# Four-layer encoder with LRU, banded attention, short-convolution mixers and FFNs

A Trainium2 kernel in raw Bass, and a series of changes to it. Each change is traced through the code, then its result is given.

Weight blocks of 128 by 2048 stream through the three slots of `raw`; outside the LRU mixers Act rounds each into `w_hi`, DVE prepares the low part, and PE multiplies high and low parts into the PSUM tensors `up` and `down`. The layers are LRU, attention, short convolution and LRU, each followed by a gated FFN, and many buffers are laid with `over` on the bytes of `h_hi`, `h_lo`, `act_hi` and `act_lo`. In attention, Act fetches position-bias runs and spreads them into `bands`, Pool masks them with `affine_select`, DVE adds them to the scores and takes the maximum, and Act, DVE and PE finish the softmax and the value product. Between blocks, DVE accumulates the modulation blocks through `prepare` or `ada_behind`, and Pool sums them through `behind`. Only explicit semaphores order the engines; `block_used` counts the blocks that PE has finished.

## The inputs

The reference program's inputs, by name, type and shape:

~~~text
x: float32 [1, 256, 1024]
c: float32 [1, 1024]
ada_w: float32 [4, 1024, 6144]
ada_b: float32 [4, 6144]
norm_g: float32 [4, 4, 1024]
ffn_w_gu: float32 [4, 1024, 5632]
ffn_w_down: float32 [4, 2816, 1024]
lru_w_in: float32 [2, 1024, 2048]
lru_conv_w: float32 [2, 4, 1024]
lru_conv_b: float32 [2, 1024]
lru_gate_w: float32 [2, 2, 2, 8, 128, 128]
lru_gate_b: float32 [2, 2, 2, 1024]
lru_lambda: float32 [2, 2, 1024]
lru_w_out: float32 [2, 1024, 1024]
na_w_qkv: float32 [1, 1024, 3072]
na_rpb: float32 [1, 16, 15, 31]
na_w_o: float32 [1, 1024, 1024]
sc_w_in: float32 [1, 1024, 3072]
sc_conv_w: float32 [1, 3, 1024]
sc_w_out: float32 [1, 1024, 1024]
~~~

## The kernel

This version passes the check below. Parts that the changes do not touch are left out, as marked.

~~~python
import concourse.bass as bass
import numpy as np
from concourse import mybir
from concourse.alu_op_type import AluOpType as ALU
from contextlib import ExitStack
P = 128
D_MODEL, SEQ, DEPTH = 1024, 256, 4
KC = D_MODEL // P
TT = SEQ // P
HALF = 512
FFN_HIDDEN = 2816
FC = FFN_HIDDEN // P
EPS = 1e-6
ROOT_MEAN = D_MODEL ** -0.5
LRU_C = 8.0
HEADS, HEAD_DIM = 16, 64
GRID_W, ROWS = 64, 4
RPB_ROWS, RPB_COLS = 15, 31
BAND = 6
BAND_RUN = (BAND - 1) * RPB_COLS + GRID_W
NEG = -1e30
BLOCK = 2048
SLOTS = 3
LRU, ATTENTION, SHORT_CONV = 0, 1, 2
GROUP = KC // 2
KINDS = [i % 3 for i in range(DEPTH)]
MIX_UP = {LRU: 8, ATTENTION: 8, SHORT_CONV: 12}
MIX_MID = {LRU: 2, ATTENTION: 4, SHORT_CONV: 0}
OUT_BLOCKS = D_MODEL // (2 * P)
FFN_DOWN = FC // 2
ADA_COLS = 384
ADA_BLOCKS = DEPTH * 6 * D_MODEL // ADA_COLS
ADA_HEAD = 2 * D_MODEL // ADA_COLS
def _layout():
    layers, b, q, act, split_norms = [], 0, 0, 0, 0
    for i, kind in enumerate(KINDS):
        mix = dict(b=b, q=q, act=act, split_norms=split_norms, up=MIX_UP[kind], mid=MIX_MID[kind])
        mix["out"] = b + mix["up"] + mix["mid"]
        b, q = mix["out"] + OUT_BLOCKS, q + mix["up"]
        if kind != LRU:
# ... lines 41 to 48 left out
LAYERS, BLOCKS = _layout()
ROUNDS = BLOCKS // SLOTS
def lru_block(mix, n):
    return mix["b"] + n + n // GROUP
def lru_gates(mix, g):
    return mix["b"] + (GROUP + 1) * g + GROUP
def plain(b):
    return any(kind == LRU and mix["b"] <= b < mix["end"] for kind, mix, _ in LAYERS)
# ... lines 57 to 60 left out
EARLY_AT = (0, 1, 2, 3, 5, 6, 7, 8, 12)
EARLY = 8
EARLY_SLOTS = 4
# ... lines 64 to 68 left out
COL_C = 0
COL_ADA_B = COL_C + KC
COL_NORM = COL_ADA_B + DEPTH * 6 * KC
COL_LRU = COL_NORM + DEPTH * 2 * KC
LRU_COLS = (4 + 1 + 4 + 2) * KC
N_LRU = KINDS.count(LRU)
COL_SC = COL_LRU + N_LRU * LRU_COLS
COLS = COL_SC + 3 * KC
def encoder(nc, stream, ada, cols, x_in, norm_g, ada_b, rpb, out):
    f32, f32r, bf16 = mybir.dt.float32, mybir.dt.float32r, mybir.dt.bfloat16
    ACT = mybir.ActivationFunctionType
    ctx = ExitStack()
    with ctx:
        def sb(name, shape, dtype=f32):
            return ctx.enter_context(nc.sbuf_tensor(name, shape, dtype))
        def sem(name):
            return ctx.enter_context(nc.semaphore(name))
        base = -(-nc.sbuf_base // 32) * 32
        h_hi = sb("h_hi", [P, KC, SEQ], f32r)
        h_lo = sb("h_lo", [P, KC, SEQ], f32r)
        act_hi = sb("act_hi", [P, FC, SEQ], f32r)
        act_lo = sb("act_lo", [P, FC, SEQ], f32r)
        chunk = SEQ * 4
        at_h_lo, at_act_hi = base + KC * chunk, base + 2 * KC * chunk
        at_act_lo = at_act_hi + FC * chunk
        def over(name, shape, offset):
            return nc.alloc_sbuf_tensor_at(name, shape, f32, offset=offset)
        h_plain = over("h_plain", [P, KC, SEQ], base)
        wide = [P, 2, GROUP, SEQ]
        lru_r = [over("lru_r0", wide, at_act_hi + KC * chunk), over("lru_r1", wide, base)]
        lru_i = [over("lru_i0", wide, at_act_lo + KC * chunk), over("lru_i1", wide, at_h_lo)]
        lru_a1 = over("lru_a1", wide, at_act_hi + KC * chunk)
        both_acts = over("both_acts", [P, 2, FC, SEQ], at_act_hi)
        lru_sq = both_acts[:, :, 2 * KC:2 * KC + GROUP, :]
        bands = [over("band0", [P, HEADS // 2, BAND, GRID_W], at_act_hi + KC * chunk),
                 over("band1", [P, HEADS // 2, BAND, GRID_W], at_act_lo + KC * chunk)]
        band_runs = [over("band_run0", [P, HEADS // 2, BAND_RUN], at_act_hi),
                     over("band_run1", [P, HEADS // 2, BAND_RUN], at_act_lo)]
        probs = over("probs", [P, 4, TT, SEQ], base)
        probs_t = over("probs_t", [P, 4, TT, SEQ], at_h_lo)
        ada_head = [over(f"ada_head{i}", [P, KC, ADA_COLS], base + i * KC * ADA_COLS * 4)
                    for i in range(ADA_HEAD)]
        at_w_hi = base + (2 * KC + 2 * FC) * chunk + SLOTS * BLOCK * 4
        ada_early = [over(f"ada_early{i}", [P, KC, ADA_COLS],
                          at_w_hi + i // 2 * SLOTS * BLOCK * 4 + i % 2 * KC * ADA_COLS * 4)
                     for i in range(EARLY_SLOTS)]
        raw = sb("raw", [P, SLOTS, BLOCK])
# ... lines 116 to 152 left out
        up = ctx.enter_context(nc.psum_tensor("up", [P, 4, HALF], f32))
        down = ctx.enter_context(nc.psum_tensor("down", [P, TT, 2, HALF], f32))
        mod_dram = nc.dram_tensor("mod_scratch", [ADA_BLOCKS, ADA_COLS], f32)
        mod_rows = mod_dram.ap().rearrange("a (o c) -> a o c", o=1)
        raw_in = [sem(f"raw_in{s}") for s in range(SLOTS)]
        hi_ready, lo_ready, block_used = sem("hi_ready"), sem("lo_ready"), sem("block_used")
        cols_in, x_loaded = sem("cols_in"), sem("x_loaded")
        ada_in, ada_head_in = sem("ada_in"), [sem(f"ada_head_in{i}") for i in range(ADA_HEAD + 1)]
        ada_early_in = [sem(f"ada_early_in{i}") for i in range(EARLY_SLOTS)]
        head_step, head_ready = sem("head_step"), sem("head_ready")
        acc_step, acc_ready, acc_free = sem("acc_step"), sem("acc_ready"), sem("acc_free")
        mod_out, mod_row_in, rows_in = sem("mod_out"), sem("mod_row_in"), sem("rows_in")
        mod_t_done, mod_col_step, mod_col_ready = sem("mod_t_done"), sem("mod_col_step"), sem("mod_col_ready")
        sum_turn = sem("sum_turn")
        gate_sum_ready, gate_row_ready = sem("gate_sum_ready"), sem("gate_row_ready")
        ident_ready, consts_ready, c_ready = sem("ident_ready"), sem("consts_ready"), sem("c_ready")
        soft_exp, soft_step = sem("soft_exp"), sem("soft_step")
        sq_m_ready, sq_x_ready = sem("sq_m_ready"), sem("sq_x_ready")
        part_ready, rs_m_ready, rs_x_ready = sem("part_ready"), sem("rs_m_ready"), sem("rs_x_ready")
        delta_ready, x_ready, xn_ready, xn_act_ready = (
            sem("delta_ready"), sem("x_ready"), sem("xn_ready"), sem("xn_act_ready"))
        xt_done, h_ready, h_hi_ready, h_lo_even, h_lo_odd = (
            sem("xt_done"), sem("h_ready"), sem("h_hi_ready"), sem("h_lo_even"), sem("h_lo_odd"))
        up_free, down_done = sem("up_free"), sem("down_done")
        side_ready = sem("side_ready")
        prod_ready, act_hi_ready, act_lo_ready = sem("prod_ready"), sem("act_hi_ready"), sem("act_lo_ready")
        conv_ready, conv_step = sem("conv_ready"), sem("conv_step")
        gates_done, gates_free, y_ready, ix_ready = sem("gates_done"), sem("gates_free"), sem("y_ready"), sem("ix_ready")
        scans_done = sem("scans_done")
        decay_ready, w_ready, root_ready, vector_step = sem("decay_ready"), sem("w_ready"), sem("root_ready"), sem("vector_step")
        q_ready, v_done, v_ready, band_spread, band_ready = sem("q_ready"), sem("v_done"), sem("v_ready"), sem("band_spread"), sem("band_ready")
        band_in = [sem(f"band_in{half}") for half in range(2)]
        scores_done, score_ready, neg_ready, exp_ready = sem("scores_done"), sem("score_ready"), sem("neg_ready"), sem("exp_ready")
        inv_ready, probs_ready, pt_done, pt_ready, pv_done = sem("inv_ready"), sem("probs_ready"), sem("pt_done"), sem("pt_ready"), sem("pv_done")
        stored = sem("stored")
        block = ctx.enter_context(nc.Block())
        def wait(eng, s, value):
            if not isinstance(value, int) or value > 0:
                eng.wait_ge(s, value)
        def each_block(eng, first, n, body):
            b, end = first, first + n
            while b < end and (b % SLOTS or b < SLOTS):
                body(b, b % SLOTS, b // SLOTS)
                b += 1
            rounds = (end - b) // SLOTS
            if rounds > 1:
                with eng.Fori(b // SLOTS, b // SLOTS + rounds) as r:
                    for s in range(SLOTS):
                        body(r * SLOTS + s, s, r)
                b += rounds * SLOTS
            while b < end:
                body(b, b % SLOTS, b // SLOTS)
                b += 1
        def straight(eng, first, n, body):
            for b in range(first, first + n):
                body(b, b % SLOTS, b // SLOTS)
        def quarters():
            for n in range(4):
# ... lines 211 to 281 left out
        def _(pe):
# ... lines 283 to 321 left out
            def up_phase(norms, b0, n, free, q0):
                def body(b, s, r):
                    pe.wait_ge(lo_ready, splits(b, lrus[0]))
                    first = isinstance(b, int) and b == b0
                    if isinstance(b, int):
                        wait(pe, free, q0 + max(b - b0 - 2, 0))
                    else:
                        pe.wait_ge(free, b + (q0 - b0 - 2))
                    for k in range(KC):
                        if first:
                            pe.wait_ge((h_lo_even, h_lo_odd)[k % 2], KC // 2 * norms + k // 2 + 1)
                        for o in range(2):
                            c0 = (2 * k + o) * P
                            last = three(up[:, s, o * SEQ:(o + 1) * SEQ], s, (h_hi, h_lo), k,
                                         slice(c0, c0 + P), slice(0, SEQ), True,
                                         start=k == 0 and o == 0, stop=k == KC - 1, check=True)
                    last.then_inc(block_used, 1)
# ... lines 339 to 357 left out
            def lru(v, mix, li):
                def loaded(b):
                    pe.wait_ge(raw_in[b % SLOTS], 16 * (b // SLOTS + 1))
                for n in range(KC):
                    b = lru_block(mix, n)
                    loaded(b)
                    wait(pe, up_free, mix["q"] + sum(lru_block(mix, m) <= b - SLOTS for m in range(KC)))
                    for k in range(KC):
                        if n == 0:
                            pe.wait_ge(h_ready, KC * v + k + 1)
                        for o in range(2):
                            c0 = (2 * k + o) * P
                            last = nc.tensor.matmul(up[:, b % SLOTS, o * SEQ:(o + 1) * SEQ],
                                                    raw[:, b % SLOTS, c0:c0 + P], h_plain[:, k, :],
                                                    start=k == 0 and o == 0, stop=k == KC - 1, skip_group_check=True)
                    last.then_inc(block_used, 1)
                    if n % GROUP == GROUP - 1:
                        gates(mix, li, n // GROUP, loaded)
                pe.wait_ge(gates_free, 2 * KC * (li + 1))
                for j in range(OUT_BLOCKS):
                    b = mix["out"] + j
                    loaded(b)
                    pe.wait_ge(prod_ready, mix["prod"] + 2 * j + 2)
                    for t in range(TT):
                        for h in range(2):
                            for kk in range(2):
                                c0 = kk * D_MODEL + h * HALF
                                last = nc.tensor.matmul(down[:, t, h, :], feat_b[:, 2 * j + kk, t * P:(t + 1) * P],
                                                        raw[:, b % SLOTS, c0:c0 + HALF],
                                                        start=j == 0 and kk == 0, stop=j == OUT_BLOCKS - 1 and kk == 1)
                            if j == OUT_BLOCKS - 1 and (t, h) != (TT - 1, 1):
                                last.then_inc(down_done, 1)
                    last.then_inc(block_used, 1)
# ... lines 391 to 405 left out
            def attention(mix):
                def scores(h):
                    p0, n = HEAD_DIM * (h % 2), h // 2
                    if h == 0:
                        pe.wait_ge(up_free, mix["q"] + mix["up"])
                    wait(pe, score_ready, TT * (h - 1))
                    for t in range(TT):
                        last = nc.tensor.matmul(up[:, h % 2, t * SEQ:(t + 1) * SEQ],
                                                feat_a[p0:p0 + HEAD_DIM, n, t * P:(t + 1) * P],
                                                feat_b[p0:p0 + HEAD_DIM, n, :],
                                                start=True, stop=True)
                    last.then_inc(scores_done, 1)
                def transpose_probs(h):
                    pe.wait_ge(probs_ready, TT * (h + 1))
                    wait(pe, pt_ready, h - 1)
                    for t in range(TT):
                        for kt in range(TT):
                            last = nc.tensor.transpose(
                                up[:, 2 + h % 2, kt * SEQ + t * P:kt * SEQ + (t + 1) * P],
                                probs[:, h % 4, t, kt * P:(kt + 1) * P], ident[:, :])
                    last.then_inc(pt_done, 1)
                def mix_values(h):
                    p0, n = HEAD_DIM * (h % 2), h // 2
                    pe.wait_ge(pt_ready, h + 1)
                    if n >= 4 and h % 2 == 0:
                        pe.wait_ge(act_lo_ready, mix["act"] + n - 3)
                    for kt in range(TT):
                        last = nc.tensor.matmul(down[p0:p0 + HEAD_DIM, (n % 4) // 2, n % 2, 0:SEQ],
                                                values[:, kt, h * HEAD_DIM:(h + 1) * HEAD_DIM],
                                                probs_t[:, h % 4, kt, :],
                                                start=kt == 0, stop=kt == TT - 1)
                    last.then_inc(pv_done, 1)
                pe.wait_ge(v_ready, 4)
                for h in range(HEADS + 3):
                    if h < HEADS:
                        scores(h)
                    if 2 <= h <= HEADS + 1:
                        transpose_probs(h - 2)
                    if h >= 3:
                        mix_values(h - 3)
                pe.wait_ge(act_lo_ready, mix["act"] + KC)
# ... lines 447 to 474 left out
        def _(act):
            def round_block(b, s, r):
                if isinstance(b, int) and (b >= BLOCKS or plain(b)):
                    return
                act.wait_ge(raw_in[s], r * 16 + 16)
                wait(act, block_used, b - SLOTS + 1)
                nc.scalar.activation(w_hi[:, s, :], raw[:, s, :], ACT.Copy).then_inc(hi_ready, 1)
            def squares_m(u):
                for n, t, h, cs in quarters():
# ... lines 484 to 509 left out
            def ffn_up(ffn):
                def body(b, s, r):
                    j = b - ffn["b"]
                    act.wait_ge(block_used, b + 1)
                    nc.scalar.activation(side[:, s, :], up[:, s, 0:SEQ], ACT.Silu).then_inc(side_ready, 1)
                    round_block(b + SLOTS, s, r + 1)
                    act.wait_ge(prod_ready, j + ffn["prod"] + 1)
                    nc.scalar.activation(act_hi[:, j, :], prod[:, s, :], ACT.Copy).then_inc(act_hi_ready, 1)
                each_block(act, ffn["b"], ffn["up"], body)
            def down_rounds(first, n):
                while n > 0 and (first + n - 1 + SLOTS >= BLOCKS or plain(first + n - 1 + SLOTS)):
                    n -= 1
                each_block(act, first, n, lambda b, s, r: round_block(b + SLOTS, s, r + 1))
            def lru(mix, li):
                c0 = COL_LRU + li * LRU_COLS
                def conv(n):
                    b = lru_block(mix, n)
                    s = b % SLOTS
                    act.wait_ge(block_used, b + 1)
                    nc.scalar.activation(feat_c[:, n, :], up[:, s, 0:SEQ], ACT.Gelu_apprx_tanh)
                    nc.scalar.activation(feat_b[:, n, :], up[:, s, SEQ:2 * SEQ], ACT.Identity,
                                         scale=col[:, c0 + 2 * KC + n:c0 + 2 * KC + n + 1],
                                         bias=col[:, c0 + 4 * KC + n:c0 + 4 * KC + n + 1])\
                        .then_inc(conv_ready, 1)
                    round_block(b + SLOTS, s, b // SLOTS + 1)
# ... lines 535 to 565 left out
                for n in range(GROUP):
                    conv(n)
                sigmoids(0)
                decays(0)
                conv(GROUP)
                roots(0)
                for n in range(GROUP + 1, KC):
                    conv(n)
                sigmoids(1)
                decays(1)
                roots(1)
                act.wait_ge(acc_ready, 1 + EARLY)
            def by_row(v):
                return v.rearrange("p (r c) -> p r c", c=GRID_W)
            def attention(mix):
                def load_band(half, rl):
                    row = half * HEADS // 2 * RPB_ROWS + 5 - rl
                    off = row * RPB_COLS + RPB_COLS // 2 - (GRID_W - 1)
                    src = bass.AP(rpb.tensor, off, [[1, GRID_W], [RPB_ROWS * RPB_COLS, HEADS // 2], [1, BAND_RUN]])
                    act.dma_start(band_runs[half][rl * GRID_W:(rl + 1) * GRID_W, :, :], src).then_inc(band_in[half], 16)
                def spread_band(half):
                    act.wait_ge(band_in[half], 16 * 2)
                    run = band_runs[half][:, :, :]
                    src = bass.AP(run.tensor, run.offset,
                                  [run.ap[0], [BAND_RUN, HEADS // 2], [RPB_COLS, BAND], [1, GRID_W]])
                    nc.scalar.activation(bands[half][:, :, :, :], src, ACT.Copy).then_inc(band_spread, 1)
                def body(b, s, r):
                    n = b - mix["b"]
                    act.wait_ge(block_used, b + 1)
                    nc.scalar.activation(by_row(feat_a[:, n, :])[:, :, ::-1], by_row(up[:, s, 0:SEQ]), ACT.Copy,
                                         scale=HEAD_DIM ** -0.5).then_inc(q_ready, 1)
                    round_block(b + SLOTS, s, r + 1)
                    if n < 4:
                        load_band(n // 2, n % 2)
                    elif n < 6:
                        spread_band(n - 4)
                straight(act, mix["b"], mix["up"], body)
                down_rounds(mix["b"] + mix["up"], mix["mid"])
                for n in range(4):
                    if n < 3:
                        act.wait_ge(v_done, n + 1)
                    else:
                        act.wait_ge(block_used, mix["out"])
                    nc.scalar.activation(values[:, n // 2, (n % 2) * HALF:(n % 2 + 1) * HALF],
                                         down[:, n // 2, n % 2, :], ACT.Copy).then_inc(v_ready, 1)
                for h in range(HEADS + 4):
                    if h < HEADS:
                        act.wait_ge(neg_ready, h + 1)
                        for t in range(TT):
                            nc.scalar.activation(probs[:, h % 4, t, :], probs[:, h % 4, t, :], ACT.Exp,
                                                 bias=sneg[:, h % 4, t:t + 1],
                                                 accum_out=ssum[:, h % 4, t:t + 1]).then_inc(exp_ready, 1)
                    if 2 <= h <= HEADS + 1:
                        g = h - 2
                        act.wait_ge(pt_done, g + 1)
                        wait(act, pv_done, g - 3)
                        nc.scalar.activation(by_row(probs_t[:, g % 4, :, :].rearrange("p t s -> p (t s)")),
                                             by_row(up[:, 2 + g % 2, :])[:, :, ::-1], ACT.Copy)\
                            .then_inc(pt_ready, 1)
                    if h >= 5 and h % 2 == 1:
                        n = (h - 5) // 2
                        act.wait_ge(pv_done, 2 * n + 2)
                        if n == 0:
                            act.wait_ge(band_spread, 2)
                        nc.scalar.activation(act_hi[:, n, :], down[:, (n % 4) // 2, n % 2, 0:SEQ],
                                             ACT.Copy).then_inc(act_hi_ready, 1)
            def short_conv(mix):
                def pair(b, s, r):
                    n = b - mix["b"]
                    act.wait_ge(block_used, b + 1)
                    nc.scalar.activation(side[:, s, :], up[:, s, SEQ:2 * SEQ], ACT.Copy).then_inc(side_ready, 1)
                    round_block(b + SLOTS, s, r + 1)
                    act.wait_ge(up_free, mix["q"] + n + 1)
                    nc.scalar.activation(feat_c[:, n, :], feat_b[:, n, :], ACT.Copy,
                                         scale=col[:, COL_SC + KC + n:COL_SC + KC + n + 1]).then_inc(conv_ready, 1)
                straight(act, mix["b"], KC, pair)
                def gate(b, s, r):
                    j = b - mix["b"] - KC
                    round_block(b + SLOTS, s, r + 1)
                    act.wait_ge(up_free, mix["q"] + KC + j + 1)
                    for n in (2 * j, 2 * j + 1):
                        nc.scalar.activation(act_hi[:, n, :], feat_a[:, n, :], ACT.Copy).then_inc(act_hi_ready, 1)
                straight(act, mix["b"] + KC, mix["up"] - KC, gate)
            act.wait_ge(cols_in, 16)
            nc.scalar.activation(c_act[:, :], col[:, COL_C:COL_C + KC], ACT.Silu).then_inc(c_ready, 1)
# ... lines 651 to 655 left out
            for i, (kind, mix, ffn) in enumerate(LAYERS):
                if kind == LRU:
                    lru(mix, li)
                    li += 1
                elif kind == ATTENTION:
                    attention(mix)
                else:
# ... lines 663 to 676 left out
        def _(dve):
# ... lines 678 to 690 left out
            def ada_block(a):
# ... lines 692 to 703 left out
                for k in range(1, KC):
# ... lines 705 to 707 left out
                    last.then_inc(acc_step if k < KC - 1 else acc_ready, 1)
            def ada_behind(b):
                a = ada_after(b)
                if a is not None:
                    ada_block(a)
            def prepare(b, s, r):
                lo_block(b + SLOTS, s)
                if isinstance(b, int):
                    ada_behind(b)
                elif s == SLOTS - 1 and ada_in_loop[0]:
                    ada_block(r + 11)
# ... lines 719 to 758 left out
            def boundary(u, end):
# ... lines 760 to 767 left out
                lo_block(end - 1 + SLOTS, (end - 1) % SLOTS)
                ada_behind(end - 2)
                ada_behind(end - 1)
            def ffn_up(ffn):
                def body(b, s, r):
                    j = b - ffn["b"]
                    dve.wait_ge(side_ready, j + ffn["side"] + 1)
                    if not isinstance(j, int) or j >= SLOTS:
                        dve.wait_ge(act_lo_ready, j + (ffn["act"] - SLOTS + 1))
                    nc.vector.tensor_tensor(prod[:, s, :], side[:, s, :], up[:, s, SEQ:2 * SEQ], ALU.mult)\
                        .then_inc(prod_ready, 1)
                    prepare(b, s, r)
                straight(dve, ffn["b"], SLOTS, body)
                each_block(dve, ffn["b"] + SLOTS, ffn["up"] - SLOTS, body)
            def lru(mix, li):
                c0 = COL_LRU + li * LRU_COLS
                def tap(k, n):
                    return col[:, c0 + k * KC + n:c0 + k * KC + n + 1]
                def conv(n):
                    b = lru_block(mix, n)
                    s = b % SLOTS
                    src = up[:, s, SEQ:2 * SEQ]
                    dve.wait_ge(conv_ready, mix["conv"] + n + 1)
                    for m, (k, d) in enumerate(((0, 2), (1, 1), (3, -1))):
                        lo, hi = max(d, 0), SEQ + min(d, 0)
                        if m:
                            dve.wait_ge(conv_step, 2 * (KC * li + n) + m)
                        last = nc.vector.scalar_tensor_tensor(
                            feat_b[:, n, lo:hi], src[:, lo - d:hi - d], tap(k, n), feat_b[:, n, lo:hi],
                            ALU.mult, ALU.add)
                        last.then_inc(conv_step if m < 2 else up_free, 1)
                def decay_exponents(g):
                    for m in range(2 * GROUP):
                        n, d = GROUP * g + m // 2, m % 2
                        dve.wait_ge(gates_free, 2 * KC * li + 2 * n + d + 1)
                        cs = (li * 2 + d) * KC + n
                        nc.vector.tensor_scalar(lru_r[g][:, d, m // 2, :], lru_r[g][:, d, m // 2, :],
                                                soft[:, 5, cs:cs + 1], None, ALU.mult).then_inc(y_ready, 1)
                def weights(g):
                    for d in range(2):
                        dve.wait_ge(decay_ready, 12 * li + 6 * g + 3 * d + 3)
                        nc.vector.scalar_tensor_tensor(lru_r[g][:, d, :, :], lru_sq[:, d, :, :], 1.0,
                                                       lru_r[g][:, d, :, :], ALU.add, ALU.mult).then_inc(w_ready, 1)
                def scans(g):
                    for d in range(2):
                        dve.wait_ge(root_ready, 4 * li + 2 * g + d + 1)
                        dve.wait_ge(ix_ready, 2 * KC * li + 2 * GROUP * (g + 1))
                        link(nc.vector.tensor_tensor(lru_r[g][:, d, :, :], lru_r[g][:, d, :, :],
                                                     lru_i[g][:, d, :, :], ALU.mult), 1)
                        step = 1 if d == 0 else -1
                        for m in range(GROUP):
                            last = nc.vector.tensor_tensor_scan(lru_i[g][:, d, m, ::step], lru_a[g][:, d, m, ::step],
                                                                lru_r[g][:, d, m, ::step], 0.0, ALU.mult, ALU.add)
                    last.then_inc(scans_done, 1)
                def mixed(g):
                    dve.wait_ge(scans_done, 2 * li + g + 1)
                    link(nc.vector.tensor_tensor(lru_i[g][:, 0, :, :], lru_i[g][:, 0, :, :], lru_i[g][:, 1, :, :],
                                                 ALU.add), 1)
                    for m in range(GROUP):
                        n = GROUP * g + m
                        nc.vector.tensor_tensor(feat_b[:, n, :], lru_i[g][:, 0, m, :], feat_c[:, n, :], ALU.mult)\
                            .then_inc(prod_ready, 1)
                for n in range(GROUP):
                    conv(n)
                    if n > 0:
                        ada_behind(lru_block(mix, n - 1))
                decay_exponents(0)
                ada_behind(lru_block(mix, GROUP - 1))
                weights(0)
                conv(GROUP)
                ada_behind(lru_gates(mix, 0))
                for n in range(GROUP + 1, KC - 1):
                    conv(n)
                    ada_behind(lru_block(mix, n - 1))
                conv(KC - 1)
                scans(0)
                mixed(0)
                decay_exponents(1)
                ada_behind(lru_block(mix, KC - 2))
                weights(1)
                scans(1)
                mixed(1)
                ada_behind(lru_block(mix, KC - 1))
                ada_behind(lru_gates(mix, 1))
            def attention(mix):
                def body(b, s, r):
                    n = b - mix["b"]
                    dve.wait_ge(q_ready, n + 1)
                    nc.vector.tensor_copy(feat_b[:, n, :], up[:, s, SEQ:2 * SEQ]).then_inc(up_free, 1)
                    prepare(b, s, r)
                straight(dve, mix["b"], mix["up"], body)
                straight(dve, mix["b"] + mix["up"], mix["mid"], prepare)
                for h in range(HEADS + 4):
                    if h < HEADS:
                        dve.wait_ge(scores_done, h + 1)
                        if h % 8 == 0:
                            dve.wait_ge(band_ready, 4 * (h // 8 + 1))
                        wait(dve, pt_done, h - 3)
                        band = bands[h // 8][:, h % 8, :, :].rearrange("p j c -> p (j c)")
                        for t in range(TT):
                            j0 = (2 - 2 * t) * GRID_W
                            nc.vector.tensor_tensor_reduce(
                                out=probs[:, h % 4, t, :], in0=up[:, h % 2, t * SEQ:(t + 1) * SEQ],
                                in1=band[:, j0:j0 + SEQ], scale=1.0, scalar=-3e38, op0=ALU.add, op1=ALU.max,
                                accum_out=smax[:, h % 4, t:t + 1]).then_inc(score_ready, 1)
                        dve.wait_ge(score_ready, TT * (h + 1))
                        nc.vector.tensor_scalar(sneg[:, h % 4, :], smax[:, h % 4, :], -1.0, None, ALU.mult)\
                            .then_inc(neg_ready, 1)
                    if 1 <= h <= HEADS:
                        g = h - 1
                        dve.wait_ge(exp_ready, TT * (g + 1))
                        nc.vector.reciprocal(sinv[:, g % 4, :], ssum[:, g % 4, :]).then_inc(inv_ready, 1)
                        dve.wait_ge(inv_ready, g + 1)
                        for t in range(TT):
                            nc.vector.tensor_scalar(probs[:, g % 4, t, :], probs[:, g % 4, t, :],
                                                    sinv[:, g % 4, t:t + 1], None, ALU.mult)\
                                .then_inc(probs_ready, 1)
                    if h >= 5 and h % 2 == 1:
                        n = (h - 5) // 2
                        dve.wait_ge(act_hi_ready, mix["act"] + n + 1)
                        nc.vector.tensor_tensor(act_lo[:, n, :], down[:, (n % 4) // 2, n % 2, 0:SEQ],
                                                act_hi[:, n, :].bitcast(f32), ALU.subtract).then_inc(act_lo_ready, 1)
            def short_conv(mix):
                def pair(b, s, r):
                    n = b - mix["b"]
                    dve.wait_ge(side_ready, mix["side"] + n + 1)
                    nc.vector.tensor_tensor(feat_b[:, n, :], up[:, s, 0:SEQ], side[:, s, :], ALU.mult)\
                        .then_inc(up_free, 1)
                    prepare(b, s, r)
                    dve.wait_ge(conv_ready, mix["conv"] + n + 1)
                    for k, d in ((0, 1), (2, -1)):
                        lo, hi = max(d, 0), SEQ + min(d, 0)
                        w = col[:, COL_SC + k * KC + n:COL_SC + k * KC + n + 1]
                        link(nc.vector.scalar_tensor_tensor(
                            feat_c[:, n, lo:hi], feat_b[:, n, lo - d:hi - d], w, feat_c[:, n, lo:hi],
                            ALU.mult, ALU.add), 1)
                straight(dve, mix["b"], KC, pair)
                def gate(b, s, r):
                    j = b - mix["b"] - KC
                    dve.wait_ge(block_used, b + 1)
                    two = slice(2 * j * SEQ, (2 * j + 2) * SEQ)
                    nc.vector.tensor_tensor(buf_a[:, two], up[:, s, :], buf_c[:, two], ALU.mult)\
                        .then_inc(up_free, 1)
                    prepare(b, s, r)
                straight(dve, mix["b"] + KC, mix["up"] - KC, gate)
# ... lines 913 to 969 left out
        def _(pool):
            def inverse_rms(sums, arrived, count, t, dst, ready):
# ... lines 972 to 980 left out
                pool.wait_ge(part_ready, parts[0])
                nc.gpsimd.tensor_tensor(dst[:, t:t + 1], part[:, t:t + 1], minus_half, ALU.pow).then_inc(ready, 1)
            parts = [0]
            def sum_ada(a):
# ... lines 985 to 990 left out
                pool.dma_start(mod_rows[a], ada_sum[0:1, :]).then_inc(mod_out, 16)
            def mod_at(i, group, rows):
                off = (6 * i + group) * D_MODEL
                return off, -(-(off + rows * P) // ADA_COLS)
# ... lines 995 to 1001 left out
            def load_gate_row(u):
# ... lines 1003 to 1007 left out
                every = [[0, P], [1, D_MODEL]]
                pool.dma_start(gate_row[:, :], bass.AP(mod_dram, off, every)).then_inc(rows_in, 16)
                pool.dma_start(bias_row[:, :], bass.AP(ada_b.tensor, (6 * i + group) * D_MODEL, every))\
                    .then_inc(rows_in, 16)
                pool.dma_start(norm_row[:, :], bass.AP(norm_g.tensor, (4 * i + 2 * part + 1) * D_MODEL, every))\
                    .then_inc(rows_in, 16)
            def make_gate_row(u):
# ... lines 1015 to 1018 left out
                nc.gpsimd.tensor_tensor(gate_row[:, :], gate_row[:, :], norm_row[:, :], ALU.mult)\
                    .then_inc(gate_row_ready, 1)
            def behind(b, s, r):
                if isinstance(b, int):
                    if b in row_work:
                        step, u = row_work[b]
                        step(u)
                    if ada_after(b) is not None:
                        sum_ada(ada_after(b))
                elif s == SLOTS - 1 and ada_in_loop[0]:
                    sum_ada(r + 11)
# ... lines 1030 to 1034 left out
            def norms(u, v):
# ... lines 1036 to 1038 left out
                if v is not None:
                    for t in range(TT):
                        inverse_rms(sq_x, sq_x_ready, 4 * v + 2 * t + 2, t, rs_x, rs_x_ready)
                    for k in range(1, KC, 2) if v % 2 or LAYERS[v // 2][0] != LRU else ():
                        pool.wait_ge(h_hi_ready, KC * LAYERS[v // 2][1 + v % 2]["split_norms"] + k + 1)
                        nc.gpsimd.tensor_tensor(h_lo[:, k, :], feat_b[:, k, :], h_hi[:, k, :].bitcast(f32),
                                                ALU.subtract).then_inc(h_lo_odd, 1)
            def act_low(n, src, base):
                pool.wait_ge(act_hi_ready, n + (base + 1))
                nc.gpsimd.tensor_tensor(act_lo[:, n, :], src, act_hi[:, n, :].bitcast(f32), ALU.subtract)\
                    .then_inc(act_lo_ready, 1)
            def out_phase(u, first, n):
# ... lines 1051 to 1053 left out
                if n > OUT_BLOCKS:
                    load_gate_row(u)
                    each_block(pool, first, n - OUT_BLOCKS, behind)
                    make_gate_row(u)
                straight(pool, end - OUT_BLOCKS, OUT_BLOCKS - 2, behind)
                norms(u, u + 1 if u + 1 < 2 * DEPTH else None)
                straight(pool, end - 2, 2, behind)
            def lru(mix, li):
                b0 = mix["b"]
                for g in range(2):
                    for b in range(b0, b0 + GROUP - 1) if g == 0 else range(lru_gates(mix, 0), lru_block(mix, KC - 2)):
                        behind(b, b % SLOTS, b // SLOTS)
                    for m in range(2 * GROUP):
                        n, d = GROUP * g + m // 2, m % 2
                        pool.wait_ge(gates_free, 2 * KC * li + 2 * n + d + 1)
                        nc.gpsimd.tensor_tensor(lru_i[g][:, d, m // 2, :], lru_i[g][:, d, m // 2, :],
                                                feat_b[:, n, :], ALU.mult).then_inc(ix_ready, 1)
                    for b in (lru_block(mix, GROUP - 1),) if g == 0 else range(lru_block(mix, KC - 2), mix["out"]):
                        behind(b, b % SLOTS, b // SLOTS)
            def attention(mix):
                def mask(half, rl):
                    pool.wait_ge(band_spread, half + 1)
                    part = bands[half][rl * GRID_W:(rl + 1) * GRID_W, :, :, :].rearrange("p h j c -> p (h j) c")
                    rows = HEADS // 2 * BAND
                    low, high = part[:, :, 0:48], part[:, :, 16:GRID_W]
                    nc.gpsimd.affine_select(out=low, in_=low, compare_op=ALU.is_ge, fill=NEG, base=8 - (GRID_W - 1),
                                            pattern=[[0, rows], [1, 48]], channel_multiplier=1)\
                        .then_inc(band_ready, 1)
                    pool.wait_ge(band_ready, 4 * half + 2 * rl + 1)
                    nc.gpsimd.affine_select(out=high, in_=high, compare_op=ALU.is_ge, fill=NEG, base=GRID_W - 1 + 7 - 16,
                                            pattern=[[0, rows], [-1, 48]], channel_multiplier=-1)\
                        .then_inc(band_ready, 1)
                    pool.wait_ge(band_ready, 4 * half + 2 * rl + 2)
                straight(pool, mix["b"], mix["up"], behind)
                for rl in range(2):
                    mask(0, rl)
                    straight(pool, mix["b"] + mix["up"] + rl, 1, behind)
                straight(pool, mix["b"] + mix["up"] + 2, mix["mid"] - 2, behind)
                for rl in range(2):
                    mask(1, rl)
            def short_conv(mix):
                straight(pool, mix["b"], KC, behind)
                def gate(b, s, r):
                    j = b - mix["b"] - KC
                    for n in (2 * j, 2 * j + 1):
                        act_low(n, feat_a[:, n, :], mix["act"])
                    behind(b, s, r)
                straight(pool, mix["b"] + KC, mix["up"] - KC, gate)
            def ffn_up(ffn):
                def body(b, s, r):
                    act_low(b - ffn["b"], prod[:, s, :], ffn["act"])
                    behind(b, s, r)
                each_block(pool, ffn["b"], ffn["up"], body)
            nc.gpsimd.memset(minus_half, -0.5).then_inc(consts_ready, 1)
            nc.gpsimd.memset(ones, 1.0).then_inc(consts_ready, 1)
            nc.gpsimd.memset(ident[:, :], 0.0).then_inc(ident_ready, 1)
            pool.wait_ge(ident_ready, 1)
            nc.gpsimd.affine_select(out=ident[:, :], in_=ident[:, :], compare_op=ALU.not_equal, fill=1.0,
                                    base=0, pattern=[[-1, P]], channel_multiplier=1).then_inc(ident_ready, 1)
            pool.wait_ge(consts_ready, 2)
            norms(None, 0)
            sum_ada(ADA_HEAD)
            li = 0
            for i, (kind, mix, ffn) in enumerate(LAYERS):
                if kind == LRU:
                    lru(mix, li)
                    li += 1
                elif kind == ATTENTION:
                    attention(mix)
                else:
# ... lines 1124 to 1146 left out
def _down_blocks(w):
    return w.reshape(-1, 2, P, D_MODEL).transpose(0, 2, 1, 3).reshape(-1, P, BLOCK)
def _columns(v):
    return np.ascontiguousarray(v.reshape(-1, P).T)
def kernel(x, c, ada_w, ada_b, norm_g, ffn_w_gu, ffn_w_down,
# ... lines 1152 to 1155 left out
    D = D_MODEL
# ... lines 1157 to 1197 left out
    for name, a in arrays.items():
        arrays[name] = np.ascontiguousarray(a)
        args.append(nc.dram_tensor(name, a.shape, mybir.dt.from_np(a.dtype), kind="ExternalInput").ap())
    out = nc.dram_tensor("out", (SEQ, D), mybir.dt.float32, kind="ExternalOutput").ap()
# ... lines 1202 to 1205 left out
~~~

## The check

Each version is built for the chip and then run in the instruction-level simulator with its race detector on. The run must end, and the outputs must be finite and agree with the reference within bounds. A version can fail by a data race (a PSUM bank conflict among them), a semaphore race, a deadlock, NaN or inf, wrong values, a read of memory that it has not written, or a refusal by the build. The simulator fills memory that was never written with NaN and refuses most reads of bytes that still belong to an earlier tile.

## Change 1, to the kernel above

~~~diff
--- before.py
+++ after.py
@@ -17,7 +17,6 @@
 GRID_W, ROWS = 64, 4
 RPB_ROWS, RPB_COLS = 15, 31
 BAND = 6
-BAND_RUN = (BAND - 1) * RPB_COLS + GRID_W
 NEG = -1e30
 BLOCK = 2048
 SLOTS = 3
@@ -102,8 +101,6 @@
         lru_sq = both_acts[:, :, 2 * KC:2 * KC + GROUP, :]
         bands = [over("band0", [P, HEADS // 2, BAND, GRID_W], at_act_hi + KC * chunk),
                  over("band1", [P, HEADS // 2, BAND, GRID_W], at_act_lo + KC * chunk)]
-        band_runs = [over("band_run0", [P, HEADS // 2, BAND_RUN], at_act_hi),
-                     over("band_run1", [P, HEADS // 2, BAND_RUN], at_act_lo)]
         probs = over("probs", [P, 4, TT, SEQ], base)
         probs_t = over("probs_t", [P, 4, TT, SEQ], at_h_lo)
         ada_head = [over(f"ada_head{i}", [P, KC, ADA_COLS], base + i * KC * ADA_COLS * 4)
@@ -180,7 +177,7 @@
         gates_done, gates_free, y_ready, ix_ready = sem("gates_done"), sem("gates_free"), sem("y_ready"), sem("ix_ready")
         scans_done = sem("scans_done")
         decay_ready, w_ready, root_ready, vector_step = sem("decay_ready"), sem("w_ready"), sem("root_ready"), sem("vector_step")
-        q_ready, v_done, v_ready, band_spread, band_ready = sem("q_ready"), sem("v_done"), sem("v_ready"), sem("band_spread"), sem("band_ready")
+        q_ready, v_done, v_ready, band_ready = sem("q_ready"), sem("v_done"), sem("v_ready"), sem("band_ready")
         band_in = [sem(f"band_in{half}") for half in range(2)]
         scores_done, score_ready, neg_ready, exp_ready = sem("scores_done"), sem("score_ready"), sem("neg_ready"), sem("exp_ready")
         inv_ready, probs_ready, pt_done, pt_ready, pv_done = sem("inv_ready"), sem("probs_ready"), sem("pt_done"), sem("pt_ready"), sem("pv_done")
@@ -578,27 +575,20 @@
             def by_row(v):
                 return v.rearrange("p (r c) -> p r c", c=GRID_W)
             def attention(mix):
-                def load_band(half, rl):
-                    row = half * HEADS // 2 * RPB_ROWS + 5 - rl
+                def load_band(half, rl, j):
+                    row = half * HEADS // 2 * RPB_ROWS + j + 5 - rl
                     off = row * RPB_COLS + RPB_COLS // 2 - (GRID_W - 1)
-                    src = bass.AP(rpb.tensor, off, [[1, GRID_W], [RPB_ROWS * RPB_COLS, HEADS // 2], [1, BAND_RUN]])
-                    act.dma_start(band_runs[half][rl * GRID_W:(rl + 1) * GRID_W, :, :], src).then_inc(band_in[half], 16)
-                def spread_band(half):
-                    act.wait_ge(band_in[half], 16 * 2)
-                    run = band_runs[half][:, :, :]
-                    src = bass.AP(run.tensor, run.offset,
-                                  [run.ap[0], [BAND_RUN, HEADS // 2], [RPB_COLS, BAND], [1, GRID_W]])
-                    nc.scalar.activation(bands[half][:, :, :, :], src, ACT.Copy).then_inc(band_spread, 1)
+                    src = bass.AP(rpb.tensor, off, [[1, GRID_W], [RPB_ROWS * RPB_COLS, HEADS // 2], [1, GRID_W]])
+                    act.dma_start(bands[half][rl * GRID_W:(rl + 1) * GRID_W, :, j, :], src)\
+                        .then_inc(band_in[half], 16)
                 def body(b, s, r):
                     n = b - mix["b"]
                     act.wait_ge(block_used, b + 1)
                     nc.scalar.activation(by_row(feat_a[:, n, :])[:, :, ::-1], by_row(up[:, s, 0:SEQ]), ACT.Copy,
                                          scale=HEAD_DIM ** -0.5).then_inc(q_ready, 1)
                     round_block(b + SLOTS, s, r + 1)
-                    if n < 4:
-                        load_band(n // 2, n % 2)
-                    elif n < 6:
-                        spread_band(n - 4)
+                    for band in range(3 * n, 3 * n + 3):
+                        load_band(band // (2 * BAND), band // BAND % 2, band % BAND)
                 straight(act, mix["b"], mix["up"], body)
                 down_rounds(mix["b"] + mix["up"], mix["mid"])
                 for n in range(4):
@@ -625,8 +615,6 @@
                     if h >= 5 and h % 2 == 1:
                         n = (h - 5) // 2
                         act.wait_ge(pv_done, 2 * n + 2)
-                        if n == 0:
-                            act.wait_ge(band_spread, 2)
                         nc.scalar.activation(act_hi[:, n, :], down[:, (n % 4) // 2, n % 2, 0:SEQ],
                                              ACT.Copy).then_inc(act_hi_ready, 1)
             def short_conv(mix):
@@ -1072,7 +1060,7 @@
                         behind(b, b % SLOTS, b // SLOTS)
             def attention(mix):
                 def mask(half, rl):
-                    pool.wait_ge(band_spread, half + 1)
+                    pool.wait_ge(band_in[half], 16 * 2 * BAND)
                     part = bands[half][rl * GRID_W:(rl + 1) * GRID_W, :, :, :].rearrange("p h j c -> p (h j) c")
                     rows = HEADS // 2 * BAND
                     low, high = part[:, :, 0:48], part[:, :, 16:GRID_W]
~~~

The change drops `band_runs` and `spread_band` and has Act load `bands` directly with 24 DMAs, three behind each up block, with `mask` waiting on `band_in[half]`. Two things are to be checked: whether every earlier access to the bytes under `bands` is ordered before the first `load_band` writes them, and whether the DMAs of each half cover its band and add up to `16 * 2 * BAND`.

`band0` starts at `at_act_hi + KC * chunk` and holds 8 * 6 * 64 * 4 = 12288 bytes, so it lies under chunks 8 to 19 of `act_hi`; `band1` lies under the same chunks of `act_lo`. Layer 0 takes 14 + 22 + 11 blocks, so attention begins at block 47, and the first `load_band` follows `act.wait_ge(block_used, b + 1)` with target 48. The Trainium skill's page "TensorE: Matmul & The Clock Gate" says matmuls complete in program order. FFN down blocks 36 to 46, which consume those chunks, are therefore finished, and so are the writes they consumed. Attention itself writes chunks 0 to 7 only, which end where the bands begin.

The calls n = 0 to 7 issue bands 0 to 23. `band // (2 * BAND)`, `band // BAND % 2` and `band % BAND` give each half every pair of `rl` and `j` once: 12 DMAs of 64 partitions. They add 12 * 16 = 192, exactly `16 * 2 * BAND`, so the wait means every one has landed. The source moves 31 elements per `j`, the step `spread_band` used, so the values are unchanged.

Verdict: it passes the check.

Result: the version passed the check.

## Change 2, on top of change 1

~~~diff
--- before.py
+++ after.py
@@ -177,8 +177,7 @@
         gates_done, gates_free, y_ready, ix_ready = sem("gates_done"), sem("gates_free"), sem("y_ready"), sem("ix_ready")
         scans_done = sem("scans_done")
         decay_ready, w_ready, root_ready, vector_step = sem("decay_ready"), sem("w_ready"), sem("root_ready"), sem("vector_step")
-        q_ready, v_done, v_ready, band_ready = sem("q_ready"), sem("v_done"), sem("v_ready"), sem("band_ready")
-        band_in = [sem(f"band_in{half}") for half in range(2)]
+        q_ready, v_done, v_ready, band_in, band_ready = sem("q_ready"), sem("v_done"), sem("v_ready"), sem("band_in"), sem("band_ready")
         scores_done, score_ready, neg_ready, exp_ready = sem("scores_done"), sem("score_ready"), sem("neg_ready"), sem("exp_ready")
         inv_ready, probs_ready, pt_done, pt_ready, pv_done = sem("inv_ready"), sem("probs_ready"), sem("pt_done"), sem("pt_ready"), sem("pv_done")
         stored = sem("stored")
@@ -575,20 +574,21 @@
             def by_row(v):
                 return v.rearrange("p (r c) -> p r c", c=GRID_W)
             def attention(mix):
-                def load_band(half, rl, j):
-                    row = half * HEADS // 2 * RPB_ROWS + j + 5 - rl
-                    off = row * RPB_COLS + RPB_COLS // 2 - (GRID_W - 1)
-                    src = bass.AP(rpb.tensor, off, [[1, GRID_W], [RPB_ROWS * RPB_COLS, HEADS // 2], [1, GRID_W]])
-                    act.dma_start(bands[half][rl * GRID_W:(rl + 1) * GRID_W, :, j, :], src)\
-                        .then_inc(band_in[half], 16)
+                for half in range(2):
+                    for rl in range(2):
+                        for j in range(BAND):
+                            row = half * HEADS // 2 * RPB_ROWS + j + 5 - rl
+                            off = row * RPB_COLS + RPB_COLS // 2 - (GRID_W - 1)
+                            src = bass.AP(rpb.tensor, off, [[1, GRID_W], [RPB_ROWS * RPB_COLS, HEADS // 2],
+                                                            [1, GRID_W]])
+                            act.dma_start(bands[half][rl * GRID_W:(rl + 1) * GRID_W, :, j, :], src)\
+                                .then_inc(band_in, 16)
                 def body(b, s, r):
                     n = b - mix["b"]
                     act.wait_ge(block_used, b + 1)
                     nc.scalar.activation(by_row(feat_a[:, n, :])[:, :, ::-1], by_row(up[:, s, 0:SEQ]), ACT.Copy,
                                          scale=HEAD_DIM ** -0.5).then_inc(q_ready, 1)
                     round_block(b + SLOTS, s, r + 1)
-                    for band in range(3 * n, 3 * n + 3):
-                        load_band(band // (2 * BAND), band // BAND % 2, band % BAND)
                 straight(act, mix["b"], mix["up"], body)
                 down_rounds(mix["b"] + mix["up"], mix["mid"])
                 for n in range(4):
@@ -845,11 +845,10 @@
                     prepare(b, s, r)
                 straight(dve, mix["b"], mix["up"], body)
                 straight(dve, mix["b"] + mix["up"], mix["mid"], prepare)
+                dve.wait_ge(band_ready, 8)
                 for h in range(HEADS + 4):
                     if h < HEADS:
                         dve.wait_ge(scores_done, h + 1)
-                        if h % 8 == 0:
-                            dve.wait_ge(band_ready, 4 * (h // 8 + 1))
                         wait(dve, pt_done, h - 3)
                         band = bands[h // 8][:, h % 8, :, :].rearrange("p j c -> p (j c)")
                         for t in range(TT):
@@ -1059,26 +1058,21 @@
                     for b in (lru_block(mix, GROUP - 1),) if g == 0 else range(lru_block(mix, KC - 2), mix["out"]):
                         behind(b, b % SLOTS, b // SLOTS)
             def attention(mix):
-                def mask(half, rl):
-                    pool.wait_ge(band_in[half], 16 * 2 * BAND)
-                    part = bands[half][rl * GRID_W:(rl + 1) * GRID_W, :, :, :].rearrange("p h j c -> p (h j) c")
-                    rows = HEADS // 2 * BAND
-                    low, high = part[:, :, 0:48], part[:, :, 16:GRID_W]
-                    nc.gpsimd.affine_select(out=low, in_=low, compare_op=ALU.is_ge, fill=NEG, base=8 - (GRID_W - 1),
-                                            pattern=[[0, rows], [1, 48]], channel_multiplier=1)\
-                        .then_inc(band_ready, 1)
-                    pool.wait_ge(band_ready, 4 * half + 2 * rl + 1)
-                    nc.gpsimd.affine_select(out=high, in_=high, compare_op=ALU.is_ge, fill=NEG, base=GRID_W - 1 + 7 - 16,
-                                            pattern=[[0, rows], [-1, 48]], channel_multiplier=-1)\
-                        .then_inc(band_ready, 1)
-                    pool.wait_ge(band_ready, 4 * half + 2 * rl + 2)
-                straight(pool, mix["b"], mix["up"], behind)
-                for rl in range(2):
-                    mask(0, rl)
-                    straight(pool, mix["b"] + mix["up"] + rl, 1, behind)
-                straight(pool, mix["b"] + mix["up"] + 2, mix["mid"] - 2, behind)
-                for rl in range(2):
-                    mask(1, rl)
+                pool.wait_ge(band_in, 16 * 4 * BAND)
+                for half in range(2):
+                    for rl in range(2):
+                        part = bands[half][rl * GRID_W:(rl + 1) * GRID_W, :, :, :].rearrange("p h j c -> p (h j) c")
+                        rows = HEADS // 2 * BAND
+                        low, high = part[:, :, 0:48], part[:, :, 16:GRID_W]
+                        nc.gpsimd.affine_select(out=low, in_=low, compare_op=ALU.is_ge, fill=NEG, base=8 - (GRID_W - 1),
+                                                pattern=[[0, rows], [1, 48]], channel_multiplier=1)\
+                            .then_inc(band_ready, 1)
+                        pool.wait_ge(band_ready, 4 * half + 2 * rl + 1)
+                        nc.gpsimd.affine_select(out=high, in_=high, compare_op=ALU.is_ge, fill=NEG, base=GRID_W - 1 + 7 - 16,
+                                                pattern=[[0, rows], [-1, 48]], channel_multiplier=-1)\
+                            .then_inc(band_ready, 1)
+                pool.wait_ge(band_ready, 8)
+                straight(pool, mix["b"], mix["up"] + mix["mid"], behind)
             def short_conv(mix):
                 straight(pool, mix["b"], KC, behind)
                 def gate(b, s, r):
~~~

The change issues all 24 band DMAs at the head of Act's `attention`, on one `band_in`, and has Pool mask both bands before its blocks and DVE wait once for `band_ready` 8. Two things are to be checked: whether all earlier accesses to the bytes under `bands` are ordered before those DMAs, and whether the band loads can finish without any `behind` work that Pool now does later.

Act's `body` rounds from block 47 + 3 = 50 on, so `round_block` for block 49 ran before `attention` was entered. That call contains `wait(act, block_used, b - SLOTS + 1)`, target 47. Matmuls complete in program order, so blocks 0 to 46 are finished, including FFN down blocks 36 to 46, which consume chunks 8 to 19 of `act_hi` and `act_lo`, the bytes under the bands. The DMAs follow on the same sequencer, so those accesses are over.

The 24 DMAs have no wait between them and add 24 * 16 = 384, which is `16 * 4 * BAND`. Pool defers only `behind` for blocks 47 to 58, while the loads needed blocks up to 46, so Pool's wait is met and no circle forms. Afterwards `straight(pool, mix["b"], mix["up"] + mix["mid"], behind)` covers the same 12 blocks.

Each `high` waits for 1, 3, 5 or 7, its own `low` included, and a `low` issued right after a `high` lies in the other 64 partitions. `pool.wait_ge(band_ready, 8)` ends all eight selects before the first `behind`, and DVE's wait for 8 covers both bands.

Verdict: it passes the check.

Result: the version passed the check.

## Change 3, to the kernel above

~~~diff
--- before.py
+++ after.py
@@ -777,8 +777,7 @@
                     nc.vector.tensor_tensor(prod[:, s, :], side[:, s, :], up[:, s, SEQ:2 * SEQ], ALU.mult)\
                         .then_inc(prod_ready, 1)
                     prepare(b, s, r)
-                straight(dve, ffn["b"], SLOTS, body)
-                each_block(dve, ffn["b"] + SLOTS, ffn["up"] - SLOTS, body)
+                each_block(dve, ffn["b"], ffn["up"], body)
             def lru(mix, li):
                 c0 = COL_LRU + li * LRU_COLS
                 def tap(k, n):
@@ -796,6 +795,7 @@
                             feat_b[:, n, lo:hi], src[:, lo - d:hi - d], tap(k, n), feat_b[:, n, lo:hi],
                             ALU.mult, ALU.add)
                         last.then_inc(conv_step if m < 2 else up_free, 1)
+                    prepare(b, s, b // SLOTS)
                 def decay_exponents(g):
                     for m in range(2 * GROUP):
                         n, d = GROUP * g + m // 2, m % 2
@@ -803,6 +803,8 @@
                         cs = (li * 2 + d) * KC + n
                         nc.vector.tensor_scalar(lru_r[g][:, d, m // 2, :], lru_r[g][:, d, m // 2, :],
                                                 soft[:, 5, cs:cs + 1], None, ALU.mult).then_inc(y_ready, 1)
+                    b = lru_gates(mix, g)
+                    prepare(b, b % SLOTS, b // SLOTS)
                 def weights(g):
                     for d in range(2):
                         dve.wait_ge(decay_ready, 12 * li + 6 * g + 3 * d + 3)
@@ -829,17 +831,12 @@
                             .then_inc(prod_ready, 1)
                 for n in range(GROUP):
                     conv(n)
-                    if n > 0:
-                        ada_behind(lru_block(mix, n - 1))
                 decay_exponents(0)
-                ada_behind(lru_block(mix, GROUP - 1))
                 weights(0)
                 conv(GROUP)
-                ada_behind(lru_gates(mix, 0))
-                for n in range(GROUP + 1, KC - 1):
-                    conv(n)
-                    ada_behind(lru_block(mix, n - 1))
-                conv(KC - 1)
+                conv(GROUP + 1)
+                conv(GROUP + 2)
+                conv(GROUP + 3)
                 scans(0)
                 mixed(0)
                 decay_exponents(1)
~~~

The change runs DVE's whole `ffn_up` through `each_block` and moves the LRU's ada work into `prepare` calls inside `conv` and `decay_exponents`. Two things are to be checked: whether the `act_lo_ready` target and `ada_block` index are right for early blocks that now fall in the `Fori`, and whether each `ada_block` of the LRU runs exactly once, counting the `ada_behind` calls left after `decay_exponents(1)`.

The first FFN starts at block 14, and 14 % 3 = 2, so one block is unrolled and the `Fori` runs r = 5 to 11, blocks 15 to 35. For blocks 15, 16 and 17, j is 1, 2 and 3, and the `act_lo_ready` targets are `ffn["act"]` minus 1, plus 0 and plus 1. The second asks nothing of this FFN; the third asks for the chunk whose slot is reused. With `ada_in_loop[0]` set, round 5 runs `ada_block(16)`, and Pool's `each_block(pool, ffn["b"], ffn["up"], body)`, whose `body` calls `behind`, sums `r + 11` over the same rounds. The `ada_block` index holds.

In layer 0 the LRU blocks are 0 to 3 and 5 to 8, all in `EARLY_AT`. The new `prepare` calls accumulate each one, ending with block 7 in `conv(6)` and block 8 in `conv(7)`. After `decay_exponents(1)`, `ada_behind(lru_block(mix, KC - 2))` takes block 7 again. `ada_block` receives only its index, so the repeat makes a wait already passed, one that cannot cover block 8's sum. DVE overwrites the accumulator while Pool's `sum_ada` for block 8 can be reading it. The repeat of block 8 after `mixed(1)` is a second fault, reached later.

Verdict: it fails with a data race.

Result: the version failed with a data race.

~~~text
RaceCondition: Single-core race (core 0)
WRITE(ada_acc) without proper synchronization with prior op READ(ada_acc) which is Pool instruction #56, but this WRITE is only synchronized with Pool instructions through #54.
Prior Instruction I-8259 :  PL PartitionAllReduce out=[dt.float32@ada_sum_set:[[384, 128], [1, 384]]] in=[dt.float32@ada_acc_set:[[384, 128], [1, 384]]] isa_opcode=240 verify=True op_name=PartitionAllReduce _channels=128 _reduce_op=ReduceOp.add  update:S[acc_free]++1
[cut]
~~~

## Change 4, on top of change 2

~~~diff
--- before.py
+++ after.py
@@ -784,6 +784,7 @@
                             feat_b[:, n, lo:hi], src[:, lo - d:hi - d], tap(k, n), feat_b[:, n, lo:hi],
                             ALU.mult, ALU.add)
                         last.then_inc(conv_step if m < 2 else up_free, 1)
+                    prepare(b, s, b // SLOTS)
                 def decay_exponents(g):
                     for m in range(2 * GROUP):
                         n, d = GROUP * g + m // 2, m % 2
@@ -791,6 +792,8 @@
                         cs = (li * 2 + d) * KC + n
                         nc.vector.tensor_scalar(lru_r[g][:, d, m // 2, :], lru_r[g][:, d, m // 2, :],
                                                 soft[:, 5, cs:cs + 1], None, ALU.mult).then_inc(y_ready, 1)
+                    b = lru_gates(mix, g)
+                    prepare(b, b % SLOTS, b // SLOTS)
                 def weights(g):
                     for d in range(2):
                         dve.wait_ge(decay_ready, 12 * li + 6 * g + 3 * d + 3)
@@ -817,17 +820,12 @@
                             .then_inc(prod_ready, 1)
                 for n in range(GROUP):
                     conv(n)
-                    if n > 0:
-                        ada_behind(lru_block(mix, n - 1))
                 decay_exponents(0)
-                ada_behind(lru_block(mix, GROUP - 1))
                 weights(0)
                 conv(GROUP)
-                ada_behind(lru_gates(mix, 0))
-                for n in range(GROUP + 1, KC - 1):
-                    conv(n)
-                    ada_behind(lru_block(mix, n - 1))
-                conv(KC - 1)
+                conv(GROUP + 1)
+                conv(GROUP + 2)
+                conv(GROUP + 3)
                 scans(0)
                 mixed(0)
                 decay_exponents(1)
~~~

The change puts a `prepare` call inside the LRU's `conv` and `decay_exponents` on DVE and deletes the `ada_behind` calls before `scans(0)`. Two things are to be checked: whether `lo_block(b + SLOTS, s)`, now reached for LRU blocks, leaves `lo_ready` and its buffer as PE expects, and whether each `ada_block` runs exactly once, given the `ada_behind` calls that remain after `decay_exponents(1)`.

In layer 0 the new calls pass b = 0 to 9, so `lo_block` is asked for blocks 3 to 12, all inside the same LRU mixer, blocks 0 to 13. PE's `lru` waits for `raw_in` in `loaded(b)` and multiplies `raw` directly; no printed line of it waits on `lo_ready`. PE therefore expects no low part for these blocks; that `lo_block` skips them, as `round_block` does by `plain(b)`, is inferred, since its lines are left out.

`lru_block` gives blocks 0 to 3 and 5 to 8, and `EARLY_AT` lists all eight. With `prepare` inside `conv`, each is accumulated there: block 7 in `conv(6)`, block 8 in `conv(7)`. `scans(0)`, `mixed(0)` and `decay_exponents(1)` follow, and then the kept line `ada_behind(lru_block(mix, KC - 2))` takes block 7 a second time. `ada_block` is given only its index, so the repeat makes the wait its first call already passed, which says nothing about the sum of block 8. DVE writes the accumulator while Pool's `sum_ada` for block 8 can still be reading it, a data race. The kept call for `lru_block(mix, KC - 1)` repeats block 8 as well, but only after `mixed(1)`, so the block 7 repeat is met first.

Verdict: it fails with a data race.

Result: the version failed with a data race.

~~~text
RaceCondition: Single-core race (core 0)
WRITE(ada_acc) without proper synchronization with prior op READ(ada_acc) which is Pool instruction #56, but this WRITE is only synchronized with Pool instructions through #54.
Prior Instruction I-8373 :  PL PartitionAllReduce out=[dt.float32@ada_sum_set:[[384, 128], [1, 384]]] in=[dt.float32@ada_acc_set:[[384, 128], [1, 384]]] isa_opcode=240 verify=True op_name=PartitionAllReduce _channels=128 _reduce_op=ReduceOp.add  update:S[acc_free]++1
[cut]
~~~
